# Layer-0 start-up reordered across the DMA, Scalar, Vector and Tensor engines, with a new product order for the first two weight units

A Trainium2 kernel in raw Bass, reviewed for correctness before it was run.

## The reference

~~~python
import jax, jax.numpy as jnp
from jax import lax
import numpy as np
D_MODEL = 1024
BATCH = 1
SEQ = 256
DEPTH = 2
N_BRANCH = 4
MIX_W = 256
SGU_GROUPS = 4
SGU_CHUNK = 128
N_Q_HEADS = 4
N_KV_HEADS = 2
HEAD_DIM = 64
WINDOW = 128
ROT_DIM = HEAD_DIM // 4
ROPE_THETA = 500000.0
SHORT_CONV = 3
CONFORMER_CONV = 31
N_GROUPS = 4
EXPERTS_PER_GROUP = 4
N_EXPERTS = N_GROUPS * EXPERTS_PER_GROUP
TOP_K = 2
D_EXPERT = 256
EPS = 1e-6
IN_WIDTHS = (MIX_W, MIX_W,
             N_Q_HEADS * HEAD_DIM, N_KV_HEADS * HEAD_DIM, N_KV_HEADS * HEAD_DIM,
             MIX_W, MIX_W, MIX_W,
             MIX_W, MIX_W)
D_IN = sum(IN_WIDTHS)
kernel_name = 'hybrid_gated_branches_hier_moe'
def rmsnorm(x, g):
    xf = x.astype(jnp.float32)
    y = xf * lax.rsqrt(jnp.mean(xf * xf, axis=-1, keepdims=True) + EPS)
    return (y * g.astype(jnp.float32)).astype(x.dtype)
def layernorm(x, g, b):
    xf = x.astype(jnp.float32)
    mu = jnp.mean(xf, axis=-1, keepdims=True)
    xc = xf - mu
    var = jnp.mean(xc * xc, axis=-1, keepdims=True)
    y = xc * lax.rsqrt(var + EPS) * g.astype(jnp.float32) + b.astype(jnp.float32)
    return y.astype(x.dtype)
def causal_dwconv(x, w):
    k, c = w.shape
    return lax.conv_general_dilated(x, w[:, None, :], window_strides=(1,), padding=[(k - 1, 0)],
                                    dimension_numbers=('NWC', 'WIO', 'NWC'), feature_group_count=c)
def split_cols(p):
    outs, start = [], 0
    for w in IN_WIDTHS:
        outs.append(p[..., start:start + w])
        start += w
    return outs
def rope_tables(positions):
    inv = ROPE_THETA ** (-jnp.arange(0, ROT_DIM, 2, dtype=jnp.float32) / ROT_DIM)
    ang = positions.astype(jnp.float32)[..., None] * inv
    return jnp.cos(ang)[:, :, None, :], jnp.sin(ang)[:, :, None, :]
def apply_partial_rope(x, cos, sin):
    half = ROT_DIM // 2
    x1 = x[..., :half].astype(jnp.float32)
    x2 = x[..., half:ROT_DIM].astype(jnp.float32)
    rot = jnp.concatenate([x1 * cos - x2 * sin, x2 * cos + x1 * sin], axis=-1).astype(x.dtype)
    return jnp.concatenate([rot, x[..., ROT_DIM:]], axis=-1)
def sgu_mixer(u, v, ln_g, ln_b, w_s, b_s):
    bsz, s, _ = u.shape
    nc = s // SGU_CHUNK
    u = jax.nn.gelu(u)
    v = layernorm(jax.nn.gelu(v), ln_g, ln_b)
    vc = v.reshape(bsz, nc, SGU_CHUNK, SGU_GROUPS, MIX_W // SGU_GROUPS)
    causal = jnp.tril(jnp.ones((SGU_CHUNK, SGU_CHUNK), dtype=bool))
    w = jnp.where(causal[None], w_s, 0)
    z = jnp.einsum('gts,bnsgc->bntgc', w, vc) + b_s.T[None, None, :, :, None]
    return u * z.reshape(bsz, s, MIX_W)
def swa_sink_attention(q, k, v, qn_g, kn_g, sinks, cos, sin):
    bsz, s, _ = q.shape
    nb = s // WINDOW
    grp = N_Q_HEADS // N_KV_HEADS
    q = apply_partial_rope(rmsnorm(q.reshape(bsz, s, N_Q_HEADS, HEAD_DIM), qn_g), cos, sin)
    k = apply_partial_rope(rmsnorm(k.reshape(bsz, s, N_KV_HEADS, HEAD_DIM), kn_g), cos, sin)
    v = v.reshape(bsz, s, N_KV_HEADS, HEAD_DIM)
    qb = q.reshape(bsz, nb, WINDOW, N_KV_HEADS, grp, HEAD_DIM)
    def band(t):
        tb = t.reshape(bsz, nb, WINDOW, N_KV_HEADS, HEAD_DIM)
        prev = jnp.pad(tb, ((0, 0), (1, 0), (0, 0), (0, 0), (0, 0)))[:, :-1]
        return jnp.concatenate([prev, tb], axis=2)
    kb, vb = band(k), band(v)
    sc = jnp.einsum('bnqhgd,bnkhd->bnhgqk', qb, kb, preferred_element_type=jnp.float32) * (HEAD_DIM ** -0.5)
    qi = jnp.arange(WINDOW)[:, None]
    ki = jnp.arange(2 * WINDOW)[None, :]
    diff = qi + WINDOW - ki
    in_win = (diff >= 0) & (diff < WINDOW)
    first = (jnp.arange(nb) == 0)[:, None, None]
    valid = in_win[None] & ~(first & (ki < WINDOW)[None])
    sc = jnp.where(valid[None, :, None, None], sc, -jnp.inf)
    sink = sinks.astype(jnp.float32).reshape(N_KV_HEADS, grp)[None, None, :, :, None, None]
    m = jnp.maximum(jnp.max(sc, axis=-1, keepdims=True), sink)
    p = jnp.exp(sc - m)
    p = p / (jnp.sum(p, axis=-1, keepdims=True) + jnp.exp(sink - m))
    o = jnp.einsum('bnhgqk,bnkhd->bnqhgd', p.astype(vb.dtype), vb)
    return o.reshape(bsz, s, N_Q_HEADS * HEAD_DIM)
def short_conv_mixer(b_gate, c_gate, xin, w3):
    return c_gate * causal_dwconv(b_gate * xin, w3)
def conformer_conv(a, gate, w31, b31, cn_g, cn_b):
    y = a * jax.nn.sigmoid(gate)
    y = causal_dwconv(y, w31) + b31
    return jax.nn.silu(layernorm(y, cn_g, cn_b))
def mixing_block(h, cos, sin, w_in, sgu_ln_g, sgu_ln_b, sgu_w, sgu_b, q_norm_g, k_norm_g, sinks,
                 conv3_w, conv31_w, conv31_b, cnorm_g, cnorm_b, w_branch, w_gate, b_gate, w_o):
    bsz, s, _ = h.shape
    a_u, a_v, b_q, b_k, b_v, c_b, c_c, c_x, d_a, d_g = split_cols(h @ w_in)
    y_a = sgu_mixer(a_u, a_v, sgu_ln_g, sgu_ln_b, sgu_w, sgu_b)
    y_b = swa_sink_attention(b_q, b_k, b_v, q_norm_g, k_norm_g, sinks, cos, sin)
    y_c = short_conv_mixer(c_b, c_c, c_x, conv3_w)
    y_d = conformer_conv(d_a, d_g, conv31_w, conv31_b, cnorm_g, cnorm_b)
    ys = jnp.stack([y_a, y_b, y_c, y_d], axis=2)
    gates = jax.nn.sigmoid(h @ w_gate + b_gate).reshape(bsz, s, N_BRANCH, D_MODEL)
    merged = jnp.einsum('bsnc,ncd,bsnd->bsd', ys, w_branch, gates)
    return merged @ w_o
def hier_moe(h, w_group, b_group, w_expert, b_expert, w_e_gate, w_e_up, w_e_down):
    bsz, s, d = h.shape
    t = h.reshape(-1, d)
    g_logits = (t @ w_group + b_group).astype(jnp.float32)
    g_idx = jnp.argmax(g_logits, axis=-1)
    g_w = jnp.take_along_axis(jax.nn.softmax(g_logits, axis=-1), g_idx[:, None], axis=-1)
    e_logits = (t @ w_expert + b_expert).astype(jnp.float32).reshape(-1, N_GROUPS, EXPERTS_PER_GROUP)
    e_in = jnp.take_along_axis(e_logits, g_idx[:, None, None], axis=1)[:, 0]
    top_v, top_i = lax.top_k(e_in, TOP_K)
    top_w = jax.nn.softmax(top_v, axis=-1) * g_w
    expert_id = g_idx[:, None] * EXPERTS_PER_GROUP + top_i
    combine = jnp.sum(jax.nn.one_hot(expert_id, N_EXPERTS, dtype=jnp.float32) * top_w[..., None], axis=1)
    hid = jax.nn.silu(jnp.einsum('td,edf->tef', t, w_e_gate)) * jnp.einsum('td,edf->tef', t, w_e_up)
    out = jnp.einsum('tef,efd,te->td', hid, w_e_down, combine.astype(t.dtype))
    return out.reshape(bsz, s, d)
def setup_inputs(seed: int = 0) -> dict:
    key = jax.random.key(seed)
    ks = jax.random.split(key, 32)
    L = DEPTH
    f32 = jnp.float32
    def nrm(k, shape, scale):
        return jax.random.normal(k, shape, dtype=f32) * scale
    def gain(k, shape):
        return 1.0 + nrm(k, shape, 0.02)
    return {
        'x': nrm(ks[0], (BATCH, SEQ, D_MODEL), 1.0),
        'positions': jnp.broadcast_to(jnp.arange(SEQ, dtype=jnp.int32)[None], (BATCH, SEQ)),
        'norm1_g': gain(ks[1], (L, D_MODEL)),
        'w_in': nrm(ks[2], (L, D_MODEL, D_IN), D_MODEL ** -0.5),
        'sgu_ln_g': gain(ks[3], (L, MIX_W)),
        'sgu_ln_b': nrm(ks[4], (L, MIX_W), 0.02),
        'sgu_w': nrm(ks[5], (L, SGU_GROUPS, SGU_CHUNK, SGU_CHUNK), SGU_CHUNK ** -0.5),
        'sgu_b': gain(ks[6], (L, SGU_GROUPS, SGU_CHUNK)),
        'q_norm_g': gain(ks[7], (L, HEAD_DIM)),
        'k_norm_g': gain(ks[8], (L, HEAD_DIM)),
        'sinks': nrm(ks[9], (L, N_Q_HEADS), 0.5),
        'conv3_w': nrm(ks[10], (L, SHORT_CONV, MIX_W), SHORT_CONV ** -0.5),
        'conv31_w': nrm(ks[11], (L, CONFORMER_CONV, MIX_W), CONFORMER_CONV ** -0.5),
        'conv31_b': nrm(ks[12], (L, MIX_W), 0.02),
        'cnorm_g': gain(ks[13], (L, MIX_W)),
        'cnorm_b': nrm(ks[14], (L, MIX_W), 0.02),
        'w_branch': nrm(ks[15], (L, N_BRANCH, MIX_W, D_MODEL), MIX_W ** -0.5),
        'w_gate': nrm(ks[16], (L, D_MODEL, N_BRANCH * D_MODEL), D_MODEL ** -0.5),
        'b_gate': nrm(ks[17], (L, N_BRANCH * D_MODEL), 0.02),
        'w_o': nrm(ks[18], (L, D_MODEL, D_MODEL), D_MODEL ** -0.5),
        'norm2_g': gain(ks[19], (L, D_MODEL)),
        'w_group': nrm(ks[20], (L, D_MODEL, N_GROUPS), D_MODEL ** -0.5),
        'b_group': nrm(ks[21], (L, N_GROUPS), 0.01),
        'w_expert': nrm(ks[22], (L, D_MODEL, N_EXPERTS), D_MODEL ** -0.5),
        'b_expert': nrm(ks[23], (L, N_EXPERTS), 0.01),
        'w_e_gate': nrm(ks[24], (L, N_EXPERTS, D_MODEL, D_EXPERT), D_MODEL ** -0.5),
        'w_e_up': nrm(ks[25], (L, N_EXPERTS, D_MODEL, D_EXPERT), D_MODEL ** -0.5),
        'w_e_down': nrm(ks[26], (L, N_EXPERTS, D_EXPERT, D_MODEL), D_EXPERT ** -0.5),
    }
def reference(x, positions, norm1_g, w_in, sgu_ln_g, sgu_ln_b, sgu_w, sgu_b, q_norm_g, k_norm_g, sinks,
              conv3_w, conv31_w, conv31_b, cnorm_g, cnorm_b, w_branch, w_gate, b_gate, w_o,
              norm2_g, w_group, b_group, w_expert, b_expert, w_e_gate, w_e_up, w_e_down):
    cos, sin = rope_tables(positions)
    for l in range(DEPTH):
        h = rmsnorm(x, norm1_g[l])
        x = x + mixing_block(h, cos, sin, w_in[l], sgu_ln_g[l], sgu_ln_b[l], sgu_w[l], sgu_b[l],
                             q_norm_g[l], k_norm_g[l], sinks[l], conv3_w[l], conv31_w[l], conv31_b[l],
                             cnorm_g[l], cnorm_b[l], w_branch[l], w_gate[l], b_gate[l], w_o[l])
        h = rmsnorm(x, norm2_g[l])
        x = x + hier_moe(h, w_group[l], b_group[l], w_expert[l], b_expert[l],
                         w_e_gate[l], w_e_up[l], w_e_down[l])
    return x
_drawn_inputs = setup_inputs
def setup_inputs(seed=0):
    import zlib
    import numpy as np
    out = dict(_drawn_inputs(seed))
    spreads = {}
    factors = {'sgu_ln_g': 20.708,
     'sgu_ln_b': 13.836,
     'q_norm_g': 4.017,
     'k_norm_g': 6.623,
     'sinks': 69.518,
     'cnorm_g': 12.097,
     'cnorm_b': 12.986,
     'b_gate': 3.25,
     'b_group': 90.123,
     'b_expert': 20.924,
     'sgu_b': 5.951,
     'norm2_g': 3.518}
    for name, (base, spread) in spreads.items():
        noise = np.random.default_rng([zlib.crc32(name.encode()), seed]).standard_normal(out[name].shape)
        drawn = base * np.exp(spread * noise) if base else spread * noise
        out[name] = __import__('jax').numpy.asarray(drawn.astype(out[name].dtype))
    for name, factor in factors.items():
        out[name] = (out[name] * factor).astype(out[name].dtype)
    return out
~~~

## The kernel before

This version passed the check below.

Parts that the change does not touch are left out, as marked.

~~~python
from contextlib import ExitStack
import numpy as np
import concourse.bass as bass
from concourse import mybir
F32 = mybir.dt.float32
F32R = mybir.dt.float32r
I32 = mybir.dt.int32
ALU = mybir.AluOpType
ACT = mybir.ActivationFunctionType
AX = mybir.AxisListType.X
P = 128
EPS = 1e-6
ROPE_THETA = 500000.0
NEG = -1.0e30
RAW = 4
PART = 4
UNIT = 2048
DMAS = 2
def trunk(nc, x_in, positions, norm1_g, w_in, sgu_ln_g, sgu_ln_b, sgu_w, sgu_b, q_norm_g, k_norm_g, sinks,
          conv3_w, conv31_w, conv31_b, cnorm_g, cnorm_b, w_branch, w_gate, b_gate, w_o,
          norm2_g, w_group, b_group, w_expert, b_expert, w_e_gate, w_e_up, w_e_down, out):
    DEPTH, D, D_IN = w_in.shape
    SEQ = x_in.shape[1]
    T = SEQ // P
    KT = D // P
    NBR, MIX = w_branch.shape[1], w_branch.shape[2]
    CT = MIX // P
    GS = sgu_w.shape[1]
    HD = q_norm_g.shape[1]
    NQ = sinks.shape[1]
    NKV = (D_IN - 7 * MIX - NQ * HD) // (2 * HD)
    NH = NQ + NKV
    ROT = HD // 4
    HALF = ROT // 2
    K3, K31 = conv3_w.shape[1], conv31_w.shape[1]
    NG = w_group.shape[2]
    NE = w_expert.shape[2]
    EPG = NE // NG
    F = w_e_gate.shape[3]
    FT = F // P
    NR = NG + NE
    assert (T, KT, CT, GS, NQ, NG, EPG, FT) == (2, 8, 2, 4, 4, 4, 4, 2) and SEQ == 256
    units_a = [("in", b, h) for b in range(4) for h in range(2)] + [("in_last", 4, h) for h in range(2)]
    GB = [0, 2, 4, 6, 1, 3, 5, 7]
# ... lines 45 to 50 left out
    NA, NM = len(units_a), len(units_m)
    assert all(n % r == 0 for n in (NA, NM) for r in (RAW, PART))
    G0, O0 = 10, 32
    GQ = [n for n, u in enumerate(units_a) if u[0] == "gate_q"]
    YU = [n for n, u in enumerate(units_a) if u[0] == "branch"]
    AHEAD = PART - 1
# ... lines 57 to 59 left out
    class At:
        def __init__(self, l, passes, moe):
            self.l, self.passes, self.moe = l, passes, moe
        def unit(self, n):
            return (self.l + 1) * NA + self.passes * NM + n if self.moe else self.l * NA + self.passes * NM + n
        def ring(self, n):
# ... lines 66 to 71 left out
    with ExitStack() as ctx:
        def sb(name, shape, dt=F32):
            return ctx.enter_context(nc.sbuf_tensor(name, shape, dt))
        def sem(name):
            return ctx.enter_context(nc.semaphore(name))
# ... lines 77 to 105 left out
        NROW = K31 + 3 + K3
        rows = sb("rows", [NROW, MIX])
        BR = NBR * KT
# ... lines 109 to 192 left out
        Y_BANKS = ((4, 5), (6, 7), (4, 5), (6, 7), (1, 2), (3, 0), (4, 5), (6, 7))
        Y_AFTER = {2: 0, 3: 1, 6: 2, 7: 3}
        O_BANKS = ((1, 2), (3, 0))
        X_BANKS = ((6, 7), (4, 5))
        GT_BANKS = (2, 6, 7, 3, 0, 4, 5, 2)
        small_bank = 1
        LG, RANK, COUNT, POSB = (0, 32), (64, 68), 72, 256
        bank = [ctx.enter_context(nc.psum_tensor(f"bank{i}", [P, 512], F32)) for i in range(8)]
        landed = [sem(f"landed{i}") for i in range(RAW)]
        hi_done = sem("hi_done")
        split_done = sem("split_done")
        unit_used = sem("unit_used")
        x_loaded, pos_loaded = [sem(f"x_loaded{t}") for t in range(T)], sem("pos_loaded")
        par_g = sem("par_g")
        par_a, par_r = sem("par_a"), sem("par_r")
        pool_consts = sem("pool_consts")
        stored = sem("stored")
        dve_step = sem("dve_step")
        names = {}
        def S(name):
            if name not in names:
                names[name] = sem(name)
            return names[name]
        DVE_STEPS = 167
        class Steps:
# ... lines 218 to 222 left out
            def do(self, ins):
                ins.then_inc(self.s, 1)
                self.n += 1
                self.eng.wait_ge(self.s, self.base + self.n)
            def mark(self, ins):
                ins.then_inc(self.s, 1)
                self.n += 1
                return self.n
            def upto(self, n):
                self.eng.wait_ge(self.s, self.base + n)
        block = ctx.enter_context(nc.Block())
        @block.sync
        def _(sp):
            for t in range(T):
                sp.dma_start(x[:, t, :], x_in[0, P * t:P * t + P, :]).then_inc(x_loaded[t], 16)
            sp.dma_start(posi[:, :], positions[0].rearrange("(t p) -> p t", p=P),
                         allow_slow_non_contiguous=True).then_inc(pos_loaded, 16)
            def norm_gains(l):
                sp.dma_start(g1[:, :], norm1_g[l].rearrange("(p c) -> p c", c=KT)).then_inc(par_g, 16)
            def mixer_parameters(l):
                sp.dma_start(lng[:, :], row(sgu_ln_g, l)).then_inc(par_a, 16)
                sp.dma_start(lnb[:, :], row(sgu_ln_b, l)).then_inc(par_a, 16)
                sp.dma_start(sgw[:, :, :], sgu_w[l].rearrange("g t s -> t g s")).then_inc(par_a, 16)
                sp.dma_start(sgb[:, :], sgu_b[l]).then_inc(par_a, 16)
                sp.dma_start(qg[:, :], row(q_norm_g, l)).then_inc(par_a, 16)
                sp.dma_start(kg[:, :], row(k_norm_g, l)).then_inc(par_a, 16)
                sp.dma_start(snk[:, :], row(sinks, l)).then_inc(par_a, 16)
                r = 0
                for w, k in ((conv31_w, K31), (conv31_b, 1), (cnorm_g, 1), (cnorm_b, 1), (conv3_w, K3)):
                    src = w[l] if k > 1 else w[l].unsqueeze(0)
                    sp.dma_start(rows[r:r + k, :], src).then_inc(par_a, 16)
                    r += k
                sp.dma_start(brow[0:BR, :], b_gate[l].rearrange("(r p) -> r p", p=P)).then_inc(par_a, 16)
                sp.dma_start(brow[BR:BR + KT, :], norm2_g[l].rearrange("(c p) -> c p", p=P)).then_inc(par_a, 16)
            def row(w, l):
                return w[l].unsqueeze(0).to_broadcast([P, w.shape[1]])
            def router_parameters(l):
                sp.dma_start(wr[:, :, 0:NG], w_group[l].rearrange("(c p) e -> p c e", p=P)).then_inc(par_r, 16)
# ... lines 261 to 263 left out
                sp.dma_start(g2[:, :], norm2_g[l].rearrange("(p c) -> p c", c=KT)).then_inc(par_r, 16)
            def load(at, n, kind, i, h, l, e=None, table=False):
                slot = at.slot(n, RAW)
                sp.wait_ge(split_done, at.ring(n))
# ... lines 268 to 270 left out
                for j in range(DMAS):
# ... lines 272 to 285 left out
                        s = w_gate[l].rearrange("(p c) m -> p c m", c=KT)[:, 2 * h + j, 512 * i:512 * i + 512]
                    elif kind == "branch":
                        d = dst.rearrange("p (r m) -> p r m", m=256)[:, 4 * j:4 * j + 4, :]
                        s = w_branch[l].rearrange("n (c p) m -> p (n c) m", p=P)[:, 4 * j:4 * j + 4, 256 * i:256 * i + 256]
                    elif kind == "out":
                        d = dst[:, 1024 * j:1024 * j + 1024]
                        s = w_o[l, P * (i + j):P * (i + j + 1), :]
                    elif kind == "gu":
                        d = dst[:, 1024 * j:1024 * j + 1024].rearrange("p (c f) -> p c f", c=4)
                        w = (w_e_gate, w_e_up)[j]
                        s = w[l, e].rearrange("(p c) f -> p c f", c=KT)[:, 4 * h:4 * h + 4, :]
                    else:
                        d = dst[:, 1024 * j:1024 * j + 1024]
                        s = w_e_down[l, e, P * j:P * j + P, :]
                    sp.dma_start(d, s).then_inc(landed[slot], 16)
            def first_units(at, l):
                for n in range(AHEAD):
                    load(at, n, *units_a[n], l)
            norm_gains(0)
            first_units(At(0, 0, False), 0)
            mixer_parameters(0)
            router_parameters(0)
            sp.wait_ge(S("tab_zero"), 1)
            for l in range(DEPTH):
                before = sp.value_load(tab[0:1, 0, 7:8], min_val=0, max_val=DEPTH * (NG + 1)) if l else 0
                at = At(l, before, False)
                for n in range(AHEAD, NA):
                    load(at, n, *units_a[n], l)
                with sp.Fori(0, NG - 1) as g:
                    at = At(l, before + g, True)
                    for n, (kind, i, h) in enumerate(units_m):
                        load(at, n, kind, i, h, l, g * EPG + i, table=n == NM - 1)
                npass = sp.value_load(tab[0:1, 0, 6:7], min_val=NG, max_val=NG + 1)
                with sp.Fori(NG - 1, npass) as p:
                    g = sp.value_load(tab[0:1, 0, bass.ds(p, 1)], min_val=0, max_val=NG - 1)
                    at = At(l, before + p, True)
                    for n, (kind, i, h) in enumerate(units_m):
                        load(at, n, kind, i, h, l, g * EPG + i)
                nxt = (l + 1) % DEPTH
                first_units(At(l + 1, before + npass, False), nxt)
                if l < DEPTH - 1:
                    sp.wait_ge(S("x_mid"), 4 * (l + 1))
# ... lines 328 to 339 left out
        def _(pool):
            k = [0]
            def step(ins):
                ins.then_inc(pool_consts, 1)
                k[0] += 1
                pool.wait_ge(pool_consts, k[0])
            g = nc.gpsimd
            step(g.memset(ones[:, :], 1.0))
            step(g.memset(ident[:, :], 0.0))
            step(g.affine_select(out=ident[:, :], in_=ident[:, :], compare_op=ALU.not_equal, fill=1.0, base=0,
                                 pattern=[[-1, P]], channel_multiplier=1))
            step(g.memset(mhalf[:, :], -0.5))
            def power(ready, dst, src, width, done, l):
                pool.wait_ge(S(ready), l + 1)
                g.tensor_tensor(dst, src, mhalf[:, 0:width], ALU.pow).then_inc(S(done), 1)
            def power_rows(ready, dst, src, done, l):
                for t in range(T):
                    pool.wait_ge(S(ready), T * l + t + 1)
                    g.tensor_tensor(dst[:, t:t + 1], src[:, t:t + 1], mhalf[:, 0:1], ALU.pow).then_inc(S(done), 1)
            power_rows("n1_ms", rs1, ms1, "n1_rs", 0)
            step(g.affine_select(out=below[:, :], in_=ones[:, :], compare_op=ALU.is_ge, fill=0.0, base=-1,
                                 pattern=[[1, P]], channel_multiplier=-1))
            step(g.affine_select(out=upto[:, :], in_=ones[:, :], compare_op=ALU.is_ge, fill=0.0, base=0,
                                 pattern=[[1, P]], channel_multiplier=-1))
            step(g.memset(amask[:, :], 0.0))
# ... lines 365 to 398 left out
        def _(act):
            a = nc.scalar
            def hi(at, n):
                slot = at.slot(n, RAW)
                act.wait_ge(landed[slot], at.landed(n))
                act.wait_ge(unit_used, at.ring(n))
                w = width(n, at.moe)
                a.activation(w_hi[:, at.slot(n, PART), 0:w], raw[:, slot, 0:w], ACT.Copy).then_inc(hi_done, 1)
            def used(at, n):
                act.wait_ge(unit_used, at.unit(n) + PART + 1)
            def pass_tokens(half, slot):
                a.activation(g_hi[:, 4 * half:4 * half + 4, :], xg[:, 4 * half:4 * half + 4, bass.ds(slot, P)],
                             ACT.Copy).then_inc(S("gp_hi"), 1)
            def square(t, h):
                a.activation(xnf[:, D * t + 512 * h:D * t + 512 * h + 512], x[:, t, 512 * h:512 * h + 512], ACT.Square,
                             accum_out=ssqh[:, t, h:h + 1]).then_inc(S("n1_ssq"), 1)
            act.wait_ge(S("ssq_zero"), 1)
            for t in range(T):
                act.wait_ge(x_loaded[t], 16)
                a.activation(xnf[:, D * t:D * t + D], x[:, t, :], ACT.Square,
                             accum_out=ssqh[:, t, 0:1]).then_inc(S("n1_ssq"), 2)
            hi(At(0, 0, False), 0)
            act.wait_ge(S("tab_zero"), 1)
            for l in range(DEPTH):
                act.wait_ge(par_g, 16 * (l + 1))
                for k in range(KT):
                    act.wait_ge(S("n1_t"), 4 * l + k % 4 + 1)
                    if k >= 4:
                        act.wait_ge(S("h_lo_done"), KT * l + k - 3)
                    a.activation(h_hi[:, k, :], bank[4 + k % 4][:, 256 * (k // 4):256 * (k // 4) + 256], ACT.Identity,
                                 scale=g1[:, k:k + 1]).then_inc(S("h_hi_done"), 1)
                before = act.value_load(tab[0:1, 0, 7:8], min_val=0, max_val=DEPTH * (NG + 1)) if l else 0
                at = At(l, before, False)
                if l == 0:
                    hi(at, 1)
                hi(at, 2)
                if l == 0:
                    act.wait_ge(S("angles"), 1)
                    a.activation(cos_sin[:, :, :, :], rope[:, 0, 0:2, 0:2, :], ACT.Sin).then_inc(S("rope_ready"), 1)
                for n in range(AHEAD, 6):
                    hi(at, n)
                used(at, 1)
                a.activation(u_t[:, :], bank[0][:, :], ACT.Gelu_apprx_tanh).then_inc(S("win_act"), 1)
                for t in range(T):
                    last = a.activation(v_n[:, t, :], bank[1][:, MIX * t:MIX * t + MIX], ACT.Gelu_apprx_tanh,
                                        accum_out=v_mu[:, t:t + 1])
                last.then_inc(S("win_act"), 1)
                hi(at, 6)
                hi(at, 7)
                used(at, 3)
                for t in range(T):
                    a.activation(qkv[:, t, :], bank[2 + t][:, :], ACT.Copy).then_inc(S("win_act"), 1)
                hi(at, 8)
                hi(at, 9)
                hi(at, 10)
# ... lines 454 to 463 left out
                def gate(i):
                    h, n = i // NBR, i % NBR
                    used(at, GQ[3] if i == 7 else G0 + 2 * i + 1)
                    if i == 0:
                        act.wait_ge(S("cols_done"), l + 1)
                    for f in range(4):
                        if i == 6 and f == 0:
                            act.wait_ge(S("o_done"), l + 1)
                        k = 4 * h + f
# ... lines 473 to 510 left out
                a.activation(d_sig[:, :, :].rearrange("p c s -> p (c s)"), d_acc[:, :, :].rearrange("p c s -> p (c s)"),
                             ACT.Square).then_inc(S("dsq_done"), 1)
                hi(at, 24)
                act.wait_ge(S("dv_done"), l + 1)
# ... lines 515 to 526 left out
                def merged_hi(k):
                    used(at, GQ[k // 2])
                    act.wait_ge(S("m_sum"), KT * l + k + 1)
                    a.activation(h_hi[:, k, :], prod[:, k % 2, 2, :], ACT.Copy).then_inc(S("m_hi_done"), 1)
                hi(at, 27)
                gate(6)
# ... lines 533 to 588 left out
                def expert_pass(at, PP, tile_next, next_slot, first):
                    ahead = At(l, PP + 1, True)
                    def silu(e):
                        act.wait_ge(unit_used, at.unit((1, 3, 6, 9)[e]) + PART + 1)
                        if not first and e == 0:
                            act.wait_ge(S("rcur_done"), PP)
                        a.activation(sil[:, e % 2, :], bank[6 + e % 2][:, 0:F], ACT.Silu,
                                     scale=rslot[:, 0:1] if first else rcur).then_inc(S("sil_done"), 1)
                    def hidden(e):
                        act.wait_ge(S("hid_tp"), EPG * PP + e + 1)
# ... lines 599 to 625 left out
                    for h in range(2):
                        if h == 0:
                            act.wait_ge(S("y_bank"), PP + 1)
                        else:
                            used(at, 11)
                        a.activation(z_hi[:, 512 * h:512 * h + 512], bank[4 + h][:, :], ACT.Copy).then_inc(S("z_hi_done"), 1)
# ... lines 632 to 634 left out
                with act.Fori(1, npass) as p:
                    tile_next = act.value_load(tab[0:1, 1, bass.ds(p + 1, 1)], min_val=0, max_val=NG - 1)
                    at = At(l, before + p, True)
                    hi(at, 2)
                    expert_pass(at, before + p, bass.ds(tile_next, 1), tile_next * P, False)
                for i in range(4 if l < DEPTH - 1 else 0):
                    act.wait_ge(S("x_out"), 2 * T * l + i + 1)
                    square(i // 2, i % 2)
        @block.vector
        def _(dve):
            v = nc.vector
            step = Steps(dve, dve_step)
            def lo(at, n):
                slot, part = at.slot(n, RAW), at.slot(n, PART)
                dve.wait_ge(hi_done, at.unit(n) + 1)
                w = width(n, at.moe)
                v.tensor_tensor(w_lo[:, part, 0:w], raw[:, slot, 0:w], w_hi[:, part, 0:w].bitcast(F32),
# ... lines 652 to 657 left out
            def bc(ap, shape, axis):
                return ap.unsqueeze(axis).to_broadcast(shape)
            v.memset(ssqh[:, :, :], 0.0).then_inc(S("ssq_zero"), 1)
            v.memset(dpad[:, :, 0:K31 - 1], 0.0).then_inc(split_done, RAW)
            v.memset(bx[:, 0, 0:K3 - 1], 0.0).then_inc(unit_used, PART)
            v.memset(bx[:, 1, 0:K3 - 1], 0.0)
            v.memset(zero[:, :].bitcast(F32), 0.0).then_inc(S("zero_done"), 1)
            step.do(v.memset(tab_f[:, :, :], 0.0))
            v.tensor_copy(tab[:, :, :], tab_f[:, :, :]).then_inc(S("tab_zero"), 1)
            def rstd_rows(l):
                for t in range(T):
                    dve.wait_ge(S("n1_ssq"), 2 * T * l + 2 * t + 2)
                    v.tensor_scalar(ms1[:, t:t + 1], ssqh[:, t, 0:1], ssqh[:, t, 1:2], float(D * EPS), ALU.add,
                                    ALU.add).then_inc(S("n1_ms"), 1)
                for t in range(T):
                    dve.wait_ge(S("n1_rs"), T * l + t + 1)
                    v.tensor_scalar(xn[:, t, :, :], x[:, t, :].rearrange("q (p c) -> q c p", c=KT), rs1[:, t:t + 1],
                                    float(D ** 0.5), ALU.mult, ALU.mult).then_inc(S("n1_x"), 1)
            rstd_rows(0)
            lo(At(0, 0, False), 0)
            def rope_angles():
                dve.wait_ge(pos_loaded, 16)
                ang = rope[:, 0, 0:2, 0:2, :]
                cyc = rope[:, 1, 0:2, 0:2, :]
                posf = v_mu
                step.do(v.tensor_copy(posf[:, :], posi[:, :]))
                inv = [float(np.float32(ROPE_THETA ** (-2.0 * j / ROT))) for j in range(HALF)]
                for j in range(HALF):
                    step.do(v.tensor_scalar(ang[:, 1, :, j], posf[:, :], inv[j], None, ALU.mult))
                step.do(v.tensor_scalar(cyc[:, 1], ang[:, 1], float(np.float32(1 / (2 * np.pi))), None, ALU.mult))
                step.do(v.tensor_scalar(cyc[:, 0], cyc[:, 1], 0.25, None, ALU.add))
                big = float(1.5 * 2 ** 23)
                step.do(v.tensor_scalar(cyc, cyc, big, None, ALU.add))
                step.do(v.tensor_scalar(cyc, cyc, big, None, ALU.subtract))
                step.do(v.tensor_copy(ang[:, 0], ang[:, 1]))
# ... lines 693 to 700 left out
            def first_tables():
                dve.wait_ge(pool_consts, 21)
                for i in range(3):
                    step.do(v.tensor_copy(tab_f[:, i, 0:NG], widx[:, 1, :]))
            for l in range(DEPTH):
                for k in range(KT):
                    dve.wait_ge(S("h_hi_done"), KT * l + k + 1)
                    v.scalar_tensor_tensor(out=h_lo[:, k, :], in0=bank[4 + k % 4][:, 256 * (k // 4):256 * (k // 4) + 256],
                                           scalar=g1[:, k:k + 1], in1=h_hi[:, k, :].bitcast(F32),
                                           op0=ALU.mult, op1=ALU.subtract).then_inc(S("h_lo_done"), 1)
                before = dve.value_load(tab[0:1, 0, 7:8], min_val=0, max_val=DEPTH * (NG + 1)) if l else 0
                at = At(l, before, False)
                if l == 0:
                    lo(at, 1)
                lo(at, 2)
                if l == 0:
                    rope_angles()
                    first_tables()
                    n_first = step.n
                step.at(n_first + DVE_STEPS * l)
                lo(at, 3)
                lo(at, 4)
                lo(at, 5)
                dve.wait_ge(S("sgw_tp"), l + 1)
                v.tensor_tensor(sgw_t[:, :, :], bank[4][:, :].rearrange("p (g t) -> p g t", g=GS),
                                bc(upto[:, :], [P, GS, P], 1), ALU.mult).then_inc(S("sgw_done"), 1)
                dve.wait_ge(S("cols_tp"), l + 1)
                v.tensor_copy(pcols[:, :], bank[5][:, 0:CT * NROW + BR + KT]).then_inc(S("cols_done"), 1)
                dve.wait_ge(par_r, 16 * 5 * (l + 1))
                dve.wait_ge(S("cols_done"), l + 1)
                v.scalar_tensor_tensor(out=wrs[:, :, :], in0=wr[:, :, :], scalar=float(D ** 0.5),
                                       in1=bc(g2c, [P, KT, NR], 2), op0=ALU.mult, op1=ALU.mult).then_inc(S("wrs_done"), 1)
                dve.wait_ge(S("win_act"), 7 * l + 2)
                step.do(v.tensor_scalar(v_mu[:, :], v_mu[:, :], -1.0 / MIX, None, ALU.mult))
                for t in range(T):
                    step.do(v.tensor_scalar(v_n[:, t, :], v_n[:, t, :], v_mu[:, t:t + 1], None, ALU.add))
# ... lines 737 to 770 left out
                cs, sn = (bc(cos_sin[:, i, :, :], [P, T, NH, HALF], 2) for i in range(2))
                for i, (aa, bb) in enumerate(((x1, cs), (x2, sn), (x2, cs), (x1, sn))):
                    step.do(v.tensor_tensor(rope[:, i], aa, bb, ALU.mult))
                step.do(v.tensor_tensor(x1, rope[:, 0], rope[:, 1], ALU.subtract))
                v.tensor_tensor(x2, rope[:, 2], rope[:, 3], ALU.add).then_inc(S("qk_done"), 1)
                lo(at, 11)
                used = lambda n: dve.wait_ge(unit_used, at.unit(n) + PART + 1)
                used(7)
                dve.wait_ge(S("win_act"), 7 * l + 6)
# ... lines 780 to 882 left out
                def merge(k):
                    pr_k = prod[:, k % 2, :, :]
                    dve.wait_ge(S("gates_done"), 32 * l + (16 if k < 4 else 32))
                    if k > 1:
                        dve.wait_ge(S("m_lo_done"), KT * l + k - 1)
# ... lines 888 to 1106 left out
                with dve.Fori(1, npass) as p:
                    tile = dve.value_load(tab[0:1, 1, bass.ds(p, 1)], min_val=0, max_val=NG - 1)
                    tile_next = dve.value_load(tab[0:1, 1, bass.ds(p + 1, 1)], min_val=0, max_val=NG - 1)
                    cw = dve.value_load(tab[0:1, 2, bass.ds(p, 1)], min_val=0, max_val=2 * NG - 1)
                    at = At(l, before + p, True)
                    lo(at, 2)
                    expert_pass(at, before + p, bass.ds(tile, 1), tile_next * P, cw, False)
                for i in range(4):
                    if i == 0:
# ... lines 1116 to 1123 left out
        def _(pe):
            mm = nc.tensor.matmul
            tp = nc.tensor.transpose
            def ready(at, n):
                pe.wait_ge(split_done, at.unit(n) + RAW + 1)
            def three(ps, a2, b2, first, last, shared=False):
                mm(ps, a2[0], b2[0], start=first, stop=False, skip_group_check=shared)
                mm(ps, a2[1], b2[0], start=False, stop=False, skip_group_check=shared)
                return mm(ps, a2[0], b2[1], start=False, stop=last, skip_group_check=shared)
            def parts(at, n, shape, **kw):
                s = at.slot(n, PART)
                return [w[:, s, :].rearrange(shape, **kw) for w in (w_hi, w_lo)]
            def both(pair, *ix):
                return [w[(slice(None),) + ix] for w in pair]
            def keep_warm(b, n):
                for _ in range(n):
                    mm(bank[b][:, 0:P], ones[:, :], ones[:, :], start=True, stop=True)
            H = [h_hi, h_lo]
            pe.wait_ge(pool_consts, 3)
            pe.wait_ge(S("zero_done"), 1)
            pe.wait_ge(S("tab_zero"), 1)
            for l in range(DEPTH):
                keep_warm(4, 16 if l else 14)
                for t in range(T):
                    pe.wait_ge(S("n1_x"), T * l + t + 1)
                    for k in (0, 4, 1, 5, 2, 6, 3, 7):
                        c = 256 * (k // 4) + P * t
                        last = tp(bank[4 + k % 4][:, c:c + P], xn[:, t, k, :], ident[:, :])
                        if t == T - 1 and k >= 4:
                            last.then_inc(S("n1_t"), 1)
                before = pe.value_load(tab[0:1, 0, 7:8], min_val=0, max_val=DEPTH * (NG + 1)) if l else 0
                at = At(l, before, False)
                def parameter_columns():
                    if l == 0:
                        pe.wait_ge(pool_consts, 21)
                    pe.wait_ge(par_a, 16 * 14 * (l + 1))
                    for g in range(GS):
                        last = tp(bank[4][:, P * g:P * g + P], sgw[:, g, :], ident[:, :])
                    last.then_inc(S("sgw_tp"), 1)
                    for c in range(CT):
                        last = tp(bank[5][:, NROW * c:NROW * c + NROW], rows[:, P * c:P * c + P], ident[0:NROW, 0:NROW])
                    last = tp(bank[5][:, CT * NROW:CT * NROW + BR + KT], brow[:, :], ident[0:BR + KT, 0:BR + KT])
                    last.then_inc(S("cols_tp"), 1)
                def tokens(job, b2, k, t, first, last, col=0, n=512, shared=False):
                    return three(bank[job][:, col:col + n], both(H, k, slice(P * t, P * t + P)), b2, first, last, shared)
                def channels(job, wp, k, kk, f, first, last):
                    fb = f % 2
                    return three(bank[job][:, 256 * fb:256 * fb + 256], both(wp, kk, slice(P * f, P * f + P)),
                                 both(H, k), first and fb == 0, last, True)
                for b in range(4):
                    for h in range(2):
                        n = 2 * b + h
                        if h == 0 and b >= 2:
                            pe.wait_ge(S("win_act"), 7 * l + 2 * (b - 1))
                        if n == 2:
                            parameter_columns()
                        ready(at, n)
                        wp = parts(at, n, "p (c m) -> p c m", c=4)
                        for kk in range(4):
                            k = 4 * h + kk
                            fi, la = k == 0, k == KT - 1
                            if b == 0:
                                pe.wait_ge(S("h_lo_done"), KT * l + k + 1)
                                for f in range(2):
                                    channels(0, wp, k, kk, f, fi, la)
                                for t in range(T):
                                    last = tokens(1, both(wp, kk, slice(256, 512)), k, t, fi and t == 0, la,
                                                  256 * t, 256, True)
                            elif b == 1:
                                for t in range(T):
                                    last = tokens(2 + t, both(wp, kk), k, t, fi, la)
                            else:
                                for f in range(4):
                                    last = channels(2 * (b % 2) + f // 2, wp, k, kk, f, fi, la)
                        last.then_inc(unit_used, 1)
                pe.wait_ge(S("win_act"), 7 * l + 5)
                for h in range(2):
                    ready(at, 8 + h)
                    wp = [w[:, 0:4, :] for w in parts(at, 8 + h, "p (c m) -> p c m", c=8)]
                    for kk in range(4):
                        for f in range(2):
                            last = channels(0, wp, 4 * h + kk, kk, f, h == 0 and kk == 0, 4 * h + kk == KT - 1)
                    last.then_inc(unit_used, 1)
                def gate_free(b, i):
                    if b == 0 and i == 0:
                        pe.wait_ge(S("win_act"), 7 * l + 6)
                    elif b == 0:
                        pe.wait_ge(S("win_dve"), 2 * l + 1)
                    elif b == 1 and i == 0:
                        pe.wait_ge(S("win_dve"), 2 * l + 2)
                    elif b == 1:
                        pe.wait_ge(S("win_act"), 7 * l + 7)
                    else:
                        pe.wait_ge(S("gates_done"), 32 * l + 4 * (b - 2) + 2 * i + 2)
                def gate_unit(b, n, k0, tiles):
                    ready(at, n)
                    wp = parts(at, n, "p (c m) -> p c m", c=4)
                    for kk in range(tiles):
                        k = k0 + kk
                        for f in range(4):
                            if k == 0 and f % 2 == 0:
                                gate_free(b, f // 2)
                            last = channels((2 * b + f // 2 + 1) % 4, wp, k, kk, f, k == 0, k == KT - 1)
                    last.then_inc(unit_used, 1)
                def gate_block(b):
                    for h in range(2):
# ... lines 1230 to 1299 left out
                Y = [y_hi, y_lo]
                def branch_slice(k):
# ... lines 1302 to 1314 left out
                    for n in range(NBR):
# ... lines 1316 to 1319 left out
                        if n == 1:
                            last.then_inc(S("y_a"), 1)
                    last.then_inc(unit_used if k % 2 else S("y_b"), 1)
                gate_unit(6, G0 + 12, 0, 4)
                branch_slice(0)
# ... lines 1325 to 1349 left out
                def logits(t, part):
                    pe.wait_ge(S("xr_dve" if part else "xr_act"), T * l + t + 1)
                    for c in range(4 * part, 4 * part + 4):
                        last = mm(bank[small_bank][:, LG[t]:LG[t] + NR], xr[:, t, c, :], wrs[:, c, :], start=c == 0,
# ... lines 1354 to 1356 left out
                def rank(t):
# ... lines 1358 to 1364 left out
                    if t:
                        mm(ps, ones[:, :], r4[:, 3, 0, :], start=False, stop=False)
                    mm(ps, below[:, :], r4[:, 3, t, :], start=False, stop=True).then_inc(S("rank_done"), 1)
                def gather(t, k):
                    for i in range(2):
# ... lines 1370 to 1376 left out
                for k in range(2):
                    last = project_half(1, k)
                last.then_inc(unit_used, 1)
                for k in range(6, KT):
                    last = project_half(0, k)
                last.then_inc(S("o_half"), 1)
                for k in range(2, 4):
                    last = project_half(1, k)
                last.then_inc(unit_used, 1)
                pe.wait_ge(S("y_evac"), 16 * l + 16)
                turn(0, 0)
# ... lines 1388 to 1395 left out
                for k in range(4, KT):
                    last = project(k, 1, 1)
                    if k % 2:
                        last.then_inc(unit_used, 1)
                rank(0)
                turn(1, 1)
# ... lines 1402 to 1429 left out
                def clear_sums():
# ... lines 1431 to 1433 left out
                    for i in range(4):
                        mm(bank[i][:, :], zero[:, 0:P], zero[:, P:P + 512], start=True, stop=False, skip_group_check=True)
                def scatter(final=False):
                    for i in range(4):
                        t, h = i // 2, i % 2
# ... lines 1439 to 1444 left out
                G = [g_hi, g_lo]
                HD_ = [hd_hi, hd_lo]
                def expert_pass(at, PP, first):
                    def gate_up(e, h, n):
# ... lines 1449 to 1452 left out
                        for c in range(4):
                            k = 4 * h + c
                            last = three(bank[6 + e % 2][:, :].rearrange("p (w f) -> p w f", w=2), both(G, k),
                                         [w[:, :, c, :] for w in wp], k == 0, k == KT - 1)
                        last.then_inc(unit_used, 1)
                    def hidden_tp(e):
                        pe.wait_ge(S("hid_done"), EPG * PP + e + 1)
# ... lines 1460 to 1462 left out
                    def down(e, n):
# ... lines 1464 to 1466 left out
                        for h in range(2):
                            if e == EPG - 1 and h == 1:
                                last.then_inc(S("y_bank"), 1)
                            for f in range(FT):
                                last = three(bank[4 + h][:, :], both(HD_, e % 2, f), both(wp, f, slice(512 * h, 512 * h + 512)),
                                             e == 0 and f == 0, e == EPG - 1 and f == FT - 1)
                        last.then_inc(unit_used, 1)
                    gate_up(0, 0, 0)
                    if first:
# ... lines 1476 to 1504 left out
_INS = ['x', 'positions', 'norm1_g', 'w_in', 'sgu_ln_g', 'sgu_ln_b', 'sgu_w', 'sgu_b', 'q_norm_g', 'k_norm_g', 'sinks',
        'conv3_w', 'conv31_w', 'conv31_b', 'cnorm_g', 'cnorm_b', 'w_branch', 'w_gate', 'b_gate', 'w_o',
        'norm2_g', 'w_group', 'b_group', 'w_expert', 'b_expert', 'w_e_gate', 'w_e_up', 'w_e_down']
def kernel(**inputs):
# ... lines 1509 to 1512 left out
    for name in _INS:
        a = np.ascontiguousarray(inputs[name])
        arrays[f"in_{name}"] = a
        args.append(nc.dram_tensor(f"in_{name}", a.shape, mybir.dt.from_np(a.dtype), kind="ExternalInput").ap())
    args.append(nc.dram_tensor("out_x", inputs["x"].shape, F32, kind="ExternalOutput").ap())
# ... lines 1518 to 1521 left out
~~~

## The change

The change shortens the start of layer 0. The first weight unit is fetched ahead of the norm gains, a fourth unit is fetched ahead of the mixer parameters, and the positions load moves later. The Scalar engine runs a small Square early, and the Tensor engine is kept busy after the transposes. For the first two units, all products that need only the high part of the weights run as soon as `hi_done` allows, and the products with the low part follow, so the weight split leaves the critical path.

~~~diff
--- before.py
+++ after.py
@@ -234,10 +234,8 @@
         @block.sync
         def _(sp):
             for t in range(T):
                 sp.dma_start(x[:, t, :], x_in[0, P * t:P * t + P, :]).then_inc(x_loaded[t], 16)
-            sp.dma_start(posi[:, :], positions[0].rearrange("(t p) -> p t", p=P),
-                         allow_slow_non_contiguous=True).then_inc(pos_loaded, 16)
             def norm_gains(l):
                 sp.dma_start(g1[:, :], norm1_g[l].rearrange("(p c) -> p c", c=KT)).then_inc(par_g, 16)
             def mixer_parameters(l):
                 sp.dma_start(lng[:, :], row(sgu_ln_g, l)).then_inc(par_a, 16)
@@ -297,20 +295,24 @@
                     else:
                         d = dst[:, 1024 * j:1024 * j + 1024]
                         s = w_e_down[l, e, P * j:P * j + P, :]
                     sp.dma_start(d, s).then_inc(landed[slot], 16)
-            def first_units(at, l):
-                for n in range(AHEAD):
+            def first_units(at, l, n0=0):
+                for n in range(n0, AHEAD):
                     load(at, n, *units_a[n], l)
+            load(At(0, 0, False), 0, *units_a[0], 0)
             norm_gains(0)
-            first_units(At(0, 0, False), 0)
+            first_units(At(0, 0, False), 0, 1)
+            load(At(0, 0, False), AHEAD, *units_a[AHEAD], 0)
+            sp.dma_start(posi[:, :], positions[0].rearrange("(t p) -> p t", p=P),
+                         allow_slow_non_contiguous=True).then_inc(pos_loaded, 16)
             mixer_parameters(0)
             router_parameters(0)
             sp.wait_ge(S("tab_zero"), 1)
             for l in range(DEPTH):
                 before = sp.value_load(tab[0:1, 0, 7:8], min_val=0, max_val=DEPTH * (NG + 1)) if l else 0
                 at = At(l, before, False)
-                for n in range(AHEAD, NA):
+                for n in range(AHEAD if l else AHEAD + 1, NA):
                     load(at, n, *units_a[n], l)
                 with sp.Fori(0, NG - 1) as g:
                     at = At(l, before + g, True)
                     for n, (kind, i, h) in enumerate(units_m):
@@ -411,8 +413,10 @@
                              ACT.Copy).then_inc(S("gp_hi"), 1)
             def square(t, h):
                 a.activation(xnf[:, D * t + 512 * h:D * t + 512 * h + 512], x[:, t, 512 * h:512 * h + 512], ACT.Square,
                              accum_out=ssqh[:, t, h:h + 1]).then_inc(S("n1_ssq"), 1)
+            act.wait_ge(pool_consts, 1)
+            a.activation(warm[:, 0:1], ones[0:1, 0:1], ACT.Square)
             act.wait_ge(S("ssq_zero"), 1)
             for t in range(T):
                 act.wait_ge(x_loaded[t], 16)
                 a.activation(xnf[:, D * t:D * t + D], x[:, t, :], ACT.Square,
@@ -432,11 +436,12 @@
                 if l == 0:
                     hi(at, 1)
                 hi(at, 2)
                 if l == 0:
+                    hi(at, AHEAD)
                     act.wait_ge(S("angles"), 1)
                     a.activation(cos_sin[:, :, :, :], rope[:, 0, 0:2, 0:2, :], ACT.Sin).then_inc(S("rope_ready"), 1)
-                for n in range(AHEAD, 6):
+                for n in range(AHEAD if l else AHEAD + 1, 6):
                     hi(at, n)
                 used(at, 1)
                 a.activation(u_t[:, :], bank[0][:, :], ACT.Gelu_apprx_tanh).then_inc(S("win_act"), 1)
                 for t in range(T):
@@ -673,9 +678,8 @@
                     dve.wait_ge(S("n1_rs"), T * l + t + 1)
                     v.tensor_scalar(xn[:, t, :, :], x[:, t, :].rearrange("q (p c) -> q c p", c=KT), rs1[:, t:t + 1],
                                     float(D ** 0.5), ALU.mult, ALU.mult).then_inc(S("n1_x"), 1)
             rstd_rows(0)
-            lo(At(0, 0, False), 0)
             def rope_angles():
                 dve.wait_ge(pos_loaded, 16)
                 ang = rope[:, 0, 0:2, 0:2, :]
                 cyc = rope[:, 1, 0:2, 0:2, :]
@@ -713,13 +717,15 @@
                 if l == 0:
                     lo(at, 1)
                 lo(at, 2)
                 if l == 0:
+                    lo(at, 3)
                     rope_angles()
                     first_tables()
                     n_first = step.n
                 step.at(n_first + DVE_STEPS * l)
-                lo(at, 3)
+                if l:
+                    lo(at, 3)
                 lo(at, 4)
                 lo(at, 5)
                 dve.wait_ge(S("sgw_tp"), l + 1)
                 v.tensor_tensor(sgw_t[:, :, :], bank[4][:, :].rearrange("p (g t) -> p g t", g=GS),
@@ -1150,8 +1156,10 @@
                         c = 256 * (k // 4) + P * t
                         last = tp(bank[4 + k % 4][:, c:c + P], xn[:, t, k, :], ident[:, :])
                         if t == T - 1 and k >= 4:
                             last.then_inc(S("n1_t"), 1)
+                if l == 0:
+                    keep_warm(3, 6)
                 before = pe.value_load(tab[0:1, 0, 7:8], min_val=0, max_val=DEPTH * (NG + 1)) if l else 0
                 at = At(l, before, False)
                 def parameter_columns():
                     if l == 0:
@@ -1169,17 +1177,41 @@
                 def channels(job, wp, k, kk, f, first, last):
                     fb = f % 2
                     return three(bank[job][:, 256 * fb:256 * fb + 256], both(wp, kk, slice(P * f, P * f + P)),
                                  both(H, k), first and fb == 0, last, True)
+                def first_products(at, n, h, wp):
+                    ks = [4 * h + kk for kk in range(4)]
+                    pe.wait_ge(hi_done, at.unit(n) + 1)
+                    for kk, k in enumerate(ks):
+                        pe.wait_ge(S("h_lo_done"), KT * l + k + 1)
+                        for hp in H:
+                            for f in range(2):
+                                mm(bank[0][:, 256 * f:256 * f + 256], wp[0][:, kk, P * f:P * f + P], hp[:, k, :],
+                                   start=k == 0 and f == 0 and hp is h_hi, stop=False, skip_group_check=True)
+                            for t in range(T):
+                                mm(bank[1][:, 256 * t:256 * t + 256], hp[:, k, P * t:P * t + P], wp[0][:, kk, 256:512],
+                                   start=k == 0 and t == 0 and hp is h_hi, stop=False, skip_group_check=True)
+                    ready(at, n)
+                    for kk, k in enumerate(ks):
+                        for f in range(2):
+                            mm(bank[0][:, 256 * f:256 * f + 256], wp[1][:, kk, P * f:P * f + P], h_hi[:, k, :],
+                               start=False, stop=k == KT - 1, skip_group_check=True)
+                        for t in range(T):
+                            last = mm(bank[1][:, 256 * t:256 * t + 256], h_hi[:, k, P * t:P * t + P], wp[1][:, kk, 256:512],
+                                      start=False, stop=k == KT - 1, skip_group_check=True)
+                    return last
                 for b in range(4):
                     for h in range(2):
                         n = 2 * b + h
                         if h == 0 and b >= 2:
                             pe.wait_ge(S("win_act"), 7 * l + 2 * (b - 1))
                         if n == 2:
                             parameter_columns()
+                        wp = parts(at, n, "p (c m) -> p c m", c=4)
+                        if l == 0 and b == 0:
+                            first_products(at, n, h, wp).then_inc(unit_used, 1)
+                            continue
                         ready(at, n)
-                        wp = parts(at, n, "p (c m) -> p c m", c=4)
                         for kk in range(4):
                             k = 4 * h + kk
                             fi, la = k == 0, k == KT - 1
                             if b == 0:
~~~

## The check

The check is the build for the chip, then a run in the instruction-level simulator with its race detector on. The run must end, and the outputs must be finite and agree with the reference within bounds. The ways it can end:

A. it passes
B. a data race: two accesses to the same memory (SBUF, PSUM or DRAM) that nothing orders, a PSUM bank conflict among them
C. a semaphore race: a wait that different increments can meet, or an increment or clear that is not ordered with a wait and can change what the wait sees
D. deadlock or hang: instructions wait on each other for ever, whether the build finds the cycle, the simulator stops, or the run times out
E. NaN or inf turns up in an output or on the way
F. wrong values: finite, but they differ from the reference by more than the check allows
G. a read of memory that was never written or still holds another tile's data, or an access out of bounds
H. the build refuses the kernel: no space, an operand or instruction that the hardware rules do not allow, or a check of the builder such as low-precision accumulation
I. the chip stops the program with an error

## The review, before the run

**Least trusted place: the low half of unit 0, `w_lo[:, 0, :]`.** The old Vector program called `lo(At(0, 0, False), 0)` after `rstd_rows(0)`. The change deletes that line. The layer loop at l = 0 then runs the eight `h_lo` products, `lo(at, 1)`, `lo(at, 2)`, the new `lo(at, 3)`, `rope_angles()`, `first_tables()`, `lo(at, 4)` and `lo(at, 5)`. No `lo(at, 0)` appears, and the hunk offsets (+4 on both sides of the gap) leave no room for an unseen insertion. Layer 0 has no earlier pass that could have split unit 0.

The Tensor engine still reads that half. `first_products` for n = 0 takes `wp = parts(at, 0, ...)`, and `wp[1]` is slot 0 of `w_lo`. It calls `ready(at, n)` and then multiplies `wp[1][:, kk, ...]` into banks 0 and 1.

**Does the wait stop it?** `ready` waits for `split_done >= unit + RAW + 1`, which is 5 for unit 0.
- The `dpad` memset gives 4.
- `lo(at, 1)` gives the fifth count, since `lo` is the per-unit step counted by `split_done`.
- That `lo` needs `hi_done >= 2`. The Scalar engine supplies it right after its `h_hi` loop, with no dependence on these products.

So the wait opens on unit 1's split, and the matmuls read slot 0 before anything has written it. The next writer of that slot is `lo(at, 4)`. It waits for `hi(4)`, which waits for unit 0 to be used, so it always comes after this read. The simulator holds NaN in such bytes.

**The rest of the count.** Every later `ready(n)` is now met by `lo(n+1)`. Data of later units stays safe, since it is only waited for longer. The count stays one short for good, so a later `ready` can never be met if the Vector engine waits on that unit's products before splitting the next one. A hang would follow if the run survived the first read. It may come wherever the Vector engine waits on a unit before splitting the next one.

**Checked and found safe**
- Early load of unit 3: RAW is 4, so it takes a fresh raw slot, and the initial `split_done` of 4 should admit it. The later loop starts at `AHEAD + 1` only for l = 0, so nothing loads twice.
- `hi(at, AHEAD)` moved ahead of `angles`: Scalar order stays 0, 1, 2, 3, and the later range skips 3. `unit_used` starts at PART = 4, enough for the first four slots.
- `lo(at, 3)` moved: it runs once per layer, under `if l == 0` or `if l`. `n_first` comes from `step.n`, which the visible `lo` code does not change.
- Positions: `rope_angles` still waits for `pos_loaded` at 16, and that DMA waits on nothing from the angles.
- `warm` write: `ones` is ordered by `pool_consts >= 1`, the first Pool step. The definition of `warm` is not in the visible text, so a small build risk remains.
- `keep_warm(3, 6)`: bank 3 has no reader yet, and the next writer is the same engine with a start flag.
- PSUM flags in `first_products`: only the first write in each bank has `start`. As the Trainium skill's PSUM page says, that clears the written bits of the whole bank in the quadrants written. The second 256 columns therefore overwrite first and then add. Unit 1 has k of at least 4 and no start.
- Product set: hi·hi, hi weight with lo activation, and lo weight with hi activation, as in `three`. Only the order of summation changes.
- `h_hi` and `h_lo` reads: each k waits for `h_lo_done`, which follows `h_hi_done`. `w_hi` is ordered by `hi_done >= unit + 1`.

**How it shows.** The earliest wrong event is the Tensor engine's read of the unwritten `w_lo` slot. It could also be reported as NaN in bank 0 or 1, or as a hang if nothing checks operands on the way. The suspicion about unit 0 is closed by no line of code.

Chances: A 3%, B 3%, C 2%, D 18%, E 22%, F 2%, G 45%, H 4%, I 1%.

Forecast: G.

## The result

The version read memory that it had not written, or went out of bounds.

~~~text
RuntimeError: Attempt to read data for sbuf tensor w_lo (id: 8) accessed memory that's uninitialized
~~~

## The repair

A later version passed the same check. Against the failing version:

~~~diff
--- before.py
+++ after.py
@@ -706,18 +706,20 @@
                 dve.wait_ge(pool_consts, 21)
                 for i in range(3):
                     step.do(v.tensor_copy(tab_f[:, i, 0:NG], widx[:, 1, :]))
             for l in range(DEPTH):
                 for k in range(KT):
                     dve.wait_ge(S("h_hi_done"), KT * l + k + 1)
                     v.scalar_tensor_tensor(out=h_lo[:, k, :], in0=bank[4 + k % 4][:, 256 * (k // 4):256 * (k // 4) + 256],
                                            scalar=g1[:, k:k + 1], in1=h_hi[:, k, :].bitcast(F32),
                                            op0=ALU.mult, op1=ALU.subtract).then_inc(S("h_lo_done"), 1)
+                    if l == 0 and k == 3:
+                        lo(At(0, 0, False), 0)
                 before = dve.value_load(tab[0:1, 0, 7:8], min_val=0, max_val=DEPTH * (NG + 1)) if l else 0
                 at = At(l, before, False)
                 if l == 0:
                     lo(at, 1)
                 lo(at, 2)
                 if l == 0:
                     lo(at, 3)
                     rope_angles()
                     first_tables()
~~~

## Why

**The fault.** The change deletes one line of the Vector program, `lo(At(0, 0, False), 0)`, which stood after `rstd_rows(0)`. It was the only call that split weight unit 0 of layer 0, that is, the only one that wrote the low half of unit 0 into `w_lo`. The change adds no other call for that unit. At l = 0 the layer loop goes through the eight `h_lo` products and then calls `lo(at, 1)`, `lo(at, 2)` and the moved `lo(at, 3)`.

The Tensor program still needs that half. For unit 0, `first_products` gets `wp = parts(at, n, "p (c m) -> p c m", c=4)`, whose second member is a slot of `w_lo`. After `ready(at, n)` it multiplies `wp[1][:, kk, P * f:P * f + P]` by `h_hi[:, k, :]`.

**Why the wait did not hold the read back.**
- `ready` waits for `split_done` to reach `at.unit(n) + RAW + 1`. For unit 0 in layer 0 that is 0 + 4 + 1 = 5.
- `v.memset(dpad[:, :, 0:K31 - 1], 0.0).then_inc(split_done, RAW)` gives 4 at the start.
- The fifth count should come from the split of unit 0. With that call gone, it comes from `lo(at, 1)`, the next call in Vector order. The end of `lo` is left out above; one count of `split_done` per call is what the waits imply.
- `lo(at, 1)` needs `hi_done` at 2. The Scalar engine supplies that through `hi(at, 1)` after its `h_hi` loop, and neither waits for the low-half products.

The semaphore counts splits and does not name units. The split of unit 1 therefore opens the wait meant for unit 0. The Tensor engine reads unit 0's slot of `w_lo`, which nothing has written, and the simulator stops with "sbuf tensor w_lo (id: 8) accessed memory that's uninitialized". The next unit that shares the slot is unit 4. Its split follows `lo(at, 3)` in Vector order, and the message fits that it had not yet written the bytes.

The earlier half of `first_products`, which waits on `hi_done` and uses `wp[0]`, is not involved: `hi(At(0, 0, False), 0)` is still in the Scalar program.

**The repair.** It adds two lines, `if l == 0 and k == 3:` and `lo(At(0, 0, False), 0)`, inside the Vector engine's `h_lo` loop. Both concern the fault, and no other line differs.

The call writes unit 0's low half and restores the missing count. `split_done` reaches 5 from unit 0 and 6 from unit 1, so each `ready` again means its own unit. This cures the fault; no check is silenced and no memory is merely filled.

The place k = 3 does not block. The split needs `hi_done` at 1, and `hi(At(0, 0, False), 0)` comes before the Scalar `h_hi` loop. That loop waits at k = 7 for `h_lo_done` at 4, which the Vector engine has reached by then. The place is also where the four `h_lo` tiles for unit 0's high-part products are ready. By the same count, restoring the call at its old place after `rstd_rows(0)` should also serve (not run).

Since the repaired version passes with all else unchanged, the early loads, the `warm` activation, `keep_warm(3, 6)` and the new product order are acceptable to this check.

**What the evidence does not settle.** With one split too few, the total of `split_done` would stay one short, and by the code a later `ready` could not be met. The run stopped earlier, so whether and where it would hang is not run. The message does not name the instruction or the offset in `w_lo`.

## On a chip

Yes, by the code: the low-part products of unit 0 would take whatever bytes the slot held and add them into banks 0 and 1, with no error from the wait. The count left one short would also make a later `ready` unsatisfiable, which the Trainium skill's page "Debugging Trainium Hangs" lists as a cause of kernel hangs; neither was run on a chip.

## The review in hindsight

The review named the cause and chose the right letter. The deciding step was to list every `lo` call for layer 0 after the deletion: "No `lo(at, 0)` appears", and to check that the hunk offsets leave no room for an unseen one.

It then asked whether `ready` would block instead, and worked the count with numbers: 4 from the `dpad` memset, the fifth from `lo(at, 1)`, against a target of 5. That arithmetic separated a read of unwritten memory from a hang at this point. It placed the hang later, behind the read, and gave it a smaller chance.

It also left 22% for NaN, although its own trace already ended at a Tensor read of bytes that nothing had written, which the simulator reports as such. Its doubt about the definition of `warm` came to nothing: the repaired version keeps that line and passes. No real flaw touches the forecast.

## What to carry to other kernels

When a change moves work between places in an engine's program, list for each unit the one producer call that is left and the consumers that still read it. A counting semaphore that many producers share does not say which unit is done, so when a producer is missing, the next one can open the wait. Work out the count at the first consumer with real numbers: together with what the next producer itself waits for, it helps tell whether the wait blocks or lets through a read of memory that nobody has written.
